# A change to a kernel

A Trainium2 kernel in raw Bass. Each change is traced through the code before it is run; then its result is given, and at the end why.

## The inputs

From the reference program:

~~~python
D_MODEL = 1024
BATCH = 1
SEQ = 256
DEPTH = 1
HEAD_DIM = 64
A_HEADS = 8
DIL_PATTERNS = ((128, 1), (512, 4), (2048, 16))
DIL_BLOCK = 128
B_HEADS = 8
B_KV_HEADS = 2
B_GROUP = B_HEADS // B_KV_HEADS
CMP_LEN = 32
CMP_STRIDE = 16
CMP_HIDDEN = 128
SEL_BLOCK = 64
SEL_TOPN = 16
SEL_Q_CHUNK = 64
CMP_OVERLAP = (1.0, 2.0, 2.0, 2.0, 1.0)
WIN_LEN = 512
WIN_BLOCK = 128
N_BRANCH = 3
REL_BUCKETS = 32
REL_MAX_DIST = 2048
N_HEADS_TOTAL = A_HEADS + B_HEADS
FFN_HIDDEN = ((-(-8 * D_MODEL // 3)) + 255) // 256 * 256
RMS_EPS = 1e-6
A_WIDTH = A_HEADS * HEAD_DIM
B_WIDTH = B_HEADS * HEAD_DIM
KV_WIDTH = B_KV_HEADS * HEAD_DIM
GATE_WIDTH = B_HEADS * N_BRANCH
IN_SPLITS = (A_WIDTH, A_WIDTH, A_WIDTH, B_WIDTH, KV_WIDTH, KV_WIDTH, KV_WIDTH, KV_WIDTH, KV_WIDTH, KV_WIDTH, GATE_WIDTH)
IN_WIDTH = sum(IN_SPLITS)
SCALE = HEAD_DIM ** -0.5
DEPTH_2 = 2
GRID_W = 64
CTX_LEN = 256
ATT_HEADS = 8
ATT_HEAD_DIM = 64
ATT_QK_DIM = ATT_HEADS * 2 * ATT_HEAD_DIM
Q_BLOCK = 128
def setup_inputs(seed=0):
    out = dict(first_inputs(seed))
    for name, value in second_inputs(seed + 1).items():
        if name != "x":
            out[name + "_2"] = value
    return out
def setup_inputs(seed=0):
    import zlib
    import numpy as np
    out = dict(_drawn_inputs(seed))
    spreads = {}
    factors = {'norm1_g': 6.628,
     'rel_bias': 3.438,
     'cmp_k_b1': 8.0,
     'cmp_v_b1': 8.0,
     'norm2_g': 3.781,
     'norm_f_g': 2.703,
     'norm_mix_g_2': 3.022,
     'conv_b_2': 8.0,
     'ssd_d_2': 8.0,
     'ssd_norm_g_2': 5.019,
     'lambda_q1_2': 3.237,
     'lambda_k1_2': 8.0,
     'lambda_q2_2': 6.235,
     'lambda_k2_2': 7.09,
     'attn_subln_g_2': 6.591}
    for name, (base, spread) in spreads.items():
        noise = np.random.default_rng([zlib.crc32(name.encode()), seed]).standard_normal(out[name].shape)
        drawn = base * np.exp(spread * noise) if base else spread * noise
        out[name] = jnp.asarray(drawn.astype(out[name].dtype))
    for name, factor in factors.items():
        out[name] = (out[name] * factor).astype(out[name].dtype)
    return out
~~~

## The kernel

This version passes the check below. Parts that the changes do not touch are left out, as marked.

~~~python
import math
from contextlib import ExitStack
import numpy as np
import concourse.bass as bass
from concourse import mybir
S = 256
T = 512
D = 1024
P = 128
KC = D // P
HD = 64
NEG = -1.0e30
EPS = 1e-6
FFN1 = 2816
FC1 = FFN1 // P
FFC = 4 * D // P
NG = 8
DI = 2048
QKV = 1024
SSD_Z = 3 * QKV
SSD_X = SSD_Z + DI
SSD_B = SSD_X + DI
SSD_C = SSD_B + 1024
SSD_DT = SSD_C + 1024
GATE_A = SSD_DT + 64
GATE_S = GATE_A + D
SLOTS = 10
LINE = 383
C_ID, C_UP, C_LO, C_ONE, C_PERM = 0, 128, 256, 384, 512
C_COS, C_SIN, C_CMP, C_SEL = 640, 896, 1152, 1182
C_END = 1184
PARAM_ROWS = {
# ... lines 33 to 38 left out
PARAM_SIZE = [116, 96, 96, 96, 96, 96]
PHASES = ["setup", "bias", "norm1", "A", "B", "wout1", "norm2", "ffn1", "down1", "normf1"]
# ... lines 41 to 43 left out
NORMS = ["norm1", "norm2", "normf1", "mixnorm0", "mlpnorm0", "mixnorm1", "mlpnorm1", "normend"]
ADA = {"ffn1": (0, 0, 8), "down1": (0, 8, 4), "f10": (1, 0, 8), "f20": (1, 8, 4)}
FWD = [2, 3, 0, 1]
BWD = [3, 2, 1, 0]
FRONT = ("x0", "x1", "B", "C", "z0", "z1")
YORDER = ([2, 3, 0, 1], [0, 1])
def state_parts(l):
    parts = []
    for i, ch in enumerate(YORDER[l]):
        for d, order in enumerate((FWD, BWD)):
            if order.index(ch):
                parts.append((i, d, order.index(ch)))
    return parts
def t5_buckets(dist):
    large = 16 + (np.log(np.maximum(dist, 1).astype(np.float32) / np.float32(16))
                  / math.log(2048 / 16) * 16).astype(np.int32)
    return np.where(dist < 16, dist, np.minimum(large, 31))
def constants():
# ... lines 62 to 86 left out
    lines = np.concatenate([np.tile(dilated, (8, 1)), np.tile(causal, (8, 1))]).astype(np.float32)
    return {"const": c, "onehot": hot, "lines": lines}
def span(at, n):
    return slice(at, at + n)
def chunked(w):
    return w.rearrange("(c p) n -> p c n", p=P)
# ... lines 93 to 97 left out
    def col(key, w, at, n=P, k0=0, k1=KC):
        tiles.append((key, [((0, k1 - k0, 0, n), w[:, k0:k1, at:at + n])]))
    def two(key, w, at0, at1):
        tiles.append((key, [((0, KC, 0, 64), w[:, :, at0:at0 + 64]), ((0, KC, 64, 64), w[:, :, at1:at1 + 64])]))
    def ada(l, u):
        w = chunked(a["ada_w_2"][l])
        for j in range(4):
            tiles.append((("ada", l, u, j), [(None, w[:, 2 * j:2 * j + 2, 512 * u:512 * u + 512])]))
# ... lines 106 to 165 left out
def softmax_units_a():
    units = []
    for h in range(2):
        for qt in range(2):
            units.append(dict(part=64 * h, q=qt * P, k0=0, nk=P * (qt + 1), head=h, qt=qt,
                              out=(64 * h, qt * P), first=True, last=True))
    return units
def softmax_units_b():
    units = []
    for r in range(4):
        for qt in range(2):
            for br in range(3):
                units.append(dict(part=64 * (r % 2), q=qt * P, k0=0, nk=15 if br == 0 else P * (qt + 1), head=r, qt=qt,
                                  branch=br, out=(64 * (r % 2), (r // 2) * S + qt * P), first=br == 0, last=br == 2))
    return units
def units_diff(layer):
    return [(h, qt, 0 if qt < 2 else S, T if qt < 2 else S) for h in range(8) for qt in range(2 if layer else 4)]
def build(nc, a, out):
    fp32 = mybir.dt.float32
    ALU = mybir.AluOpType
    ACT = mybir.ActivationFunctionType
    AX = mybir.AxisListType
# ... lines 188 to 194 left out
    cs_dram = nc.dram_tensor("cs_rows", [64, T], fp32, kind="Internal")
    line_dram = nc.dram_tensor("bias_lines", [16, LINE], fp32, kind="Internal")
    ctx = ExitStack()
    with ctx:
        def sb(name, shape):
            return ctx.enter_context(nc.sbuf_tensor(name, shape, fp32))
        def sem(name):
            return ctx.enter_context(nc.semaphore(name))
        hT = sb("hT", [P, KC, T])
        xnT = sb("xnT", [P, KC, T])
        W = sb("W", [P, SLOTS, KC, P])
        BIG = sb("BIG", [P, 16384])
        TMP = sb("TMP", [P, 13000])
# ... lines 208 to 216 left out
        PSA = ctx.enter_context(nc.psum_tensor("ps", [P, 8, 512], fp32))
        PS = [PSA[:, b, :] for b in range(8)]
# ... lines 219 to 222 left out
        SBANK = [0, 1, 7]
        DEPTH = len(SBANK)
# ... lines 225 to 248 left out
        yz, attT, mT = carve(BIG, (16, T), (KC, T), (KC, T))
        csb, ec, zs = carve(BIG[:, 8192:], (4, 2, 4, P), (4, 4, P), (2, 2, T))
        hid2, = carve(BIG, (FFC, T))
        (tabs, ssq, xs, xc, xcd, cbm, btm, mt, H, ysq) = carve(
            TMP, (4, 4, 64), (T,), (4, T), (2, 4, S), (2, 2, S), (2, 4, P), (T,), (4, 4, P), (2, 3, S), (2, T))
        dtw = carve(BIG[:, 4096:], (T,), (T,), (T,), (T,), (T,), (T,), (4, HD), (T,))
# ... lines 255 to 270 left out
            {k: sem(f"{k}_{x}") for k in ("A", "B", "att")}
            for x in ("scores", "max", "exp", "prob", "probT", "probTs", "value", "kept_out"))
        rnd = {k: sem(f"{k}_round") for k in ("A", "B")}
        kept = {k: sem(f"{k}_kept") for k in ("A", "B", "att")}
# ... lines 275 to 285 left out
        names = ("center", "conv", "xs", "gated", "tr", "btm", "xc", "xcd", "cbm", "states", "h", "skip",
                 "below", "mexp", "mready", "eexp", "ec", "ychunk", "y1", "ysq", "acc")
        ssd = {(l, x): sem(f"ssd{l}_{x}") for l in range(2) for x in names}
        csb_in = [sem(f"cs_broadcast{ch}") for ch in range(4)]
        out_t, out_e, out_d = sem("out_transposed"), sem("out_copied"), sem("out_stored")
        tiles_of = {"wout1": 8, "ffn1": 2 * FC1, "down1": 8}
# ... lines 292 to 299 left out
        def begin(eng, ph):
            if phase_no[ph]:
                eng.wait_ge(phase_done, 3 * phase_no[ph])
        def end(eng):
            eng.drain()
            eng.sem_inc(phase_done, 1)
        def made(eng, key):
            n = number[key]
            eng.wait_ge(slot_used[n % SLOTS], n // SLOTS + 1)
        def flat(v):
            return v.rearrange("p a b -> p (a b)")
        def wide_slot(s):
            return flat(W[:, s, :, :]).rearrange("p (k n) -> p k n", n=512)
        def wide(l):
            return S if l else T
        def segments(n):
            return [(0, 0, S)] + ([(1, S, T)] if n == T else [])
        def tap(l, g, t, k):
            return prmT[:, 2 + 2 * l + k // 3, span(32 * (k % 3) + (2 * g, 2 * g + 1, g + 16, g + 24)[t], 1)]
        block = ctx.enter_context(nc.Block())
        @block.sync
# ... lines 321 to 337 left out
        def _(pool):
# ... lines 339 to 341 left out
            def row(name, src):
                g, r = PARAM_ROWS[name]
                n = src.shape[0]
                pool.dma_start(rows[r:r + n, g, :], src).then_inc(in_rows, 16)
            def vec(v):
                return v.rearrange("(r p) -> r p", p=P)
# ... lines 348 to 374 left out
            for k, x in enumerate(("q1", "k1", "q2", "k2")):
                pool.dma_start(lamv[:, k, :], a[f"lambda_{x}_2"].rearrange("(o l) d -> o (l d)", o=1)
                               .to_broadcast([P, P])).then_inc(in_small, 16)
            begin(pool, "bias")
            pool.dma_start(onehot[0:32, :], a["onehot"]).then_inc(in_w, 16)
            pool.dma_start(lines_c, a["lines"]).then_inc(in_w, 16)
# ... lines 381 to 391 left out
            for l in range(2):
                pool.wait_ge(dt_dve, 9 * l + 7)
                pool.dma_start(cs_dram[:, :], dtw[7][0:64, :]).then_inc(cs_out, 16)
                pool.wait_ge(cs_out, 16 * (l + 1))
                order = YORDER[l]
                n_ch = len(order)
                parts = state_parts(l)
                R = lambda x, n: pool.wait_ge(ssd[l, x], n)
                def broadcast(g, i):
                    ch = order[i]
                    if g:
                        R("mexp", 2 * (n_ch * (g - 1) + i) + 2)
                        R("eexp", len(parts) * (g - 1) + max(k for k, part in enumerate(parts) if part[0] == i) + 1)
                    for d in range(2):
                        pool.dma_start(csb[:, ch, d, :, :], bass.AP(
                            tensor=cs_dram, offset=(g * 4 + 32 * d) * T + ch * P, ap=[[0, P], [T, 4], [1, P]]))\
                            .then_inc(csb_in[ch], 16)
                for i in range(n_ch):
                    broadcast(0, i)
                for g in range(NG):
                    for i, ch in enumerate(order):
                        for k, (place, d, _) in enumerate(parts):
                            if place == i:
# ... lines 415 to 431 left out
        def _(act):
            A = nc.scalar.activation
            def copy(dst, src):
                return A(dst, src, ACT.Copy)
            def squares(name, n):
                k = NORMS.index(name)
                begin(act, name)
                for c in range(KC):
                    A(xnT[:, c, 0:n], hT[:, c, 0:n], ACT.Square).then_inc(n_sq, 1)
                act.wait_ge(n_ms, k + 1)
                A(rb[:, 0:n], rb[:, 0:n], ACT.Sqrt).then_inc(n_rt, 1)
            def shifted(name, l, which, n):
                squares(name, n)
                k = NORMS.index(name)
                for c in range(KC):
                    act.wait_ge(n_x, 8 * k + c + 1)
                    for m, lo, hi in segments(n):
                        A(xnT[:, c, lo:hi], xnT[:, c, lo:hi], ACT.Identity, bias=modc[:, l, 24 * which + c, m:m + 1])
                end(act)
            def soft(name, i, n_units, u, w, pbuf, ptbuf, src, scale, colt):
                base = i * n_units
                act.wait_ge(u_mx[name], base + (w + 1))
                A(pbuf[:, w % DEPTH, 0:u["nk"]], src, ACT.Exp, bias=colt[:, w % DEPTH, 0:1], scale=scale,
                  accum_out=colt[:, w % DEPTH, 1:2]).then_inc(u_ex[name], 1)
            def soft_t(name, i, n_units, u, w, ptbuf):
                act.wait_ge(u_tp[name], i * n_units + (w + 1))
                nk = u["nk"]
                if nk < P:
                    copy(ptbuf[0:nk, w % DEPTH, 0:P], PS[2][0:nk, 0:P]).then_inc(u_pt[name], 1)
                else:
                    copy(ptbuf[:, w % DEPTH, 0:nk], PS[2][:, 0:nk]).then_inc(u_pt[name], 1)
            def soft_all(name, i, src_of, scale, pbuf, ptbuf, colt):
                us = units[name]
                ahead = DEPTH - 1
                for w in range(len(us) + ahead):
                    if w < len(us):
                        soft(name, i, len(us), us[w], w, pbuf, ptbuf, src_of(us[w], w), scale, colt)
                    if w >= ahead:
                        soft_t(name, i, len(us), us[w - ahead], w - ahead, ptbuf)
# ... lines 471 to 481 left out
            act.wait_ge(in_small, 16 * 13)
            A(small[0:64, 2:4], small[0:64, 2:4], ACT.Exp)
            act.wait_ge(set_s, 1)
            A(small[:, 12:16], small[:, 8:12], ACT.Exp).then_inc(set_s, 1)
            end(act)
            begin(act, "bias")
            end(act)
            squares("norm1", S)
# ... lines 490 to 498 left out
                act.sem_inc(rnd["A"], 1)
            end(act)
            begin(act, "B")
            for g in range(2):
# ... lines 503 to 509 left out
                for n, prm in enumerate(("kb1", "vb1")):
                    col = PARAM_ROWS[prm][1]
                    act.wait_ge(cmp_s, g * 4 + (n + 1))
                    A(hidc[:, n, :], PS[3 * n][:, 0:15], ACT.Gelu_apprx_tanh,
                      bias=prmT[:, 0, col:col + 1]).then_inc(cmp_e, 1)
                act.wait_ge(cmp_s, g * 4 + 4)
                copy(kcmp[:, :], PS[1][:, 0:15]).then_inc(cmp_e, 1)
# ... lines 517 to 536 left out
            for l in range(2):
# ... lines 538 to 542 left out
                xb, ax, e, den, z, w2, tot, csr = dtw
                order = YORDER[l]
                n_ch = len(order)
                parts = state_parts(l)
                R = lambda x, n: act.wait_ge(ssd[l, x], n)
                def wide_of(t):
                    return T if t < 3 else n_tok
                def center(g, t):
                    made(act, ("ssd", l, g, FRONT[t]))
                    if g:
                        R("tr", 3 * g)
                        if t < 2:
                            R("skip", 2 * (g - 1) + t + 1)
                        if t == 3:
                            R("ec", len(parts) * g)
                    n = wide_of(t)
                    A(xs[:, t, 0:n], PS[t % 2][:, 0:n], ACT.Copy, scale=tap(l, g, t, 2)).then_inc(ssd[l, "center"], 1)
                def activated(g, t):
                    R("conv", 4 * g + t + 1)
                    n = wide_of(t)
                    A(xs[:, t, 0:n], xs[:, t, 0:n], ACT.Silu, bias=tap(l, g, t, 5)).then_inc(ssd[l, "xs"], 1)
                def gated(g, t):
                    made(act, ("ssd", l, g, f"z{t}"))
                    if g >= 2:
                        R("y1", 2 * (g - 2) + 2)
                    A(zs[:, g % 2, t, 0:n_tok], PS[t][:, 0:n_tok], ACT.Silu).then_inc(ssd[l, "gated"], 1)
                def decays(g, i):
                    ch = order[i]
                    act.wait_ge(csb_in[ch], 32 * (8 * l * (ch < 2) + g + 1))
                    c = n_ch * g + i
                    if c >= 2:
                        R("ychunk", c - 1)
                    for d in range(2):
                        for h in range(4):
                            last = A(mt[:, (2 * c + d) % 4, h, :], csb[:, ch, d, h, :], ACT.Relu, scale=-1.0,
                                     bias=tabs[:, 2, ch, span(g * 4 + 32 * d + h, 1)])
                        last.then_inc(ssd[l, "below"], 1)
                    for d in range(2):
                        R("below", 2 * c + d + 1)
                        m = mt[:, (2 * c + d) % 4, :, :]
                        A(m, m, ACT.Exp, scale=-1.0).then_inc(ssd[l, "mexp"], 1)
                    for k, (place, d, _) in enumerate(parts):
                        if place == i:
                            n = len(parts) * g + k
                            if n >= 4:
                                R("ychunk", n_ch * ((n - 4) // len(parts)) + parts[(n - 4) % len(parts)][0] + 1)
                            A(ec[:, n % 4, :, :], csb[:, ch, d, :, :], ACT.Exp).then_inc(ssd[l, "eexp"], 1)
                def finish(g):
                    for t in range(2):
                        R("y1", 2 * g + t + 1)
                        if g:
                            R("acc", 2 * g - 1)
                        y = yz[:, 2 * g + t, 0:n_tok]
                        A(ysq[:, t, 0:n_tok], y, ACT.Square).then_inc(ssd[l, "ysq"], 1)
                        A(y, y, ACT.Copy, scale=prmT[:, 0, span(64 + 16 * l + 2 * g + t, 1)])
                act.wait_ge(dt_dve, 9 * l + 1)
                A(e[0:64, :], ax[0:64, :], ACT.Exp, scale=-1.0).then_inc(dt_act, 1)
                center(0, 0)
                center(0, 1)
                act.wait_ge(dt_pe, 6 * l + 2)
                copy(flat(tabs[:, 0, :, :]), PS[5][:, 0:256]).then_inc(dt_act, 1)
                act.wait_ge(dt_pe, 6 * l + 3)
                copy(flat(tot), PS[6][:, 0:256]).then_inc(dt_act, 1)
                center(0, 2)
                act.wait_ge(dt_pe, 6 * l + 6)
                A(flat(tabs[:, 3, :, :]), PS[3][:, 0:256], ACT.Exp).then_inc(dt_act, 1)
                act.wait_ge(dt_dve, 9 * l + 8)
                act.drain()
                A(tabs[:, 1, :, :], tabs[:, 1, :, :], ACT.Exp).then_inc(dt_act, 1)
                center(0, 3)
                for t in range(4):
                    activated(0, t)
                for t in range(2):
                    gated(0, t)
                for g in range(NG):
                    more = g < NG - 1
                    R("tr", 3 * g + 1)
                    if g:
                        R("states", 3 * g)
                    copy(btm[:, :], PS[6][:, :]).then_inc(ssd[l, "btm"], 1)
                    decays(g, 0)
                    decays(g, 1)
                    R("xs", 4 * g + 2)
                    for t in range(2):
                        A(yz[:, 2 * g + t, 0:n_tok], xs[:, t, 0:n_tok], ACT.Copy,
                          scale=dcol[:, l, span(2 * g + t, 1)]).then_inc(ssd[l, "skip"], 1)
                    if more:
                        center(g + 1, 0)
                        center(g + 1, 1)
                    if l == 0:
                        decays(g, 2)
                    if more:
                        center(g + 1, 2)
                    if l == 0:
                        decays(g, 3)
                    if more:
                        center(g + 1, 3)
                        for t in range(4):
                            activated(g + 1, t)
                        for t in range(2):
                            gated(g + 1, t)
                    finish(g)
                end(act)
                name = f"att{l}"
                nq = n_tok // P
                us = units[name]
                begin(act, name)
                act.wait_ge(ssd_ms, l + 1)
                A(ssq[:, 0:n_tok], ssq[:, 0:n_tok], ACT.Sqrt).then_inc(ssd_rt, 1)
                def keep(h, t):
                    made(act, ("att", l, h, t))
                    if t == "q":
                        A(qk[:, h % 2, 0, 0:n_tok], PS[4][:, 0:n_tok], ACT.Copy, scale=HD ** -0.5).then_inc(kept["att"], 1)
                    elif t == "k":
                        copy(qk[:, h % 2, 1, :], PS[5][:, :]).then_inc(kept["att"], 1)
                    else:
                        if h >= 2:
                            act.wait_ge(u_pv["att"], 32 * l + (h - 1) * nq)
                        copy(flat(va[:, h % 2, :, :]), PS[4][:, :]).then_inc(kept["att"], 1)
                def prob_t(s):
                    nk = us[s][3]
                    act.wait_ge(u_tp["att"], 32 * l + s + 1)
                    if s >= 2:
                        act.wait_ge(u_pv["att"], 32 * l + s - 1)
                    copy(PTa[:, s % 2, 0:nk], PS[6][:, 0:nk]).then_inc(u_pt["att"], 1)
                def squares_of(s):
                    h, qt = us[s][0:2]
                    act.wait_ge(u_out["att"], 32 * l + s + 1)
                    if s:
                        act.wait_ge(o_sq, 32 * l + s)
                    A(junk[:, :], otm[:, qt, h, :], ACT.Square, accum_out=oss[:, qt, h:h + 1]).then_inc(o_sq, 1)
                for t in "qkv":
                    keep(0, t)
                for s, (h, qt, k0, nk) in enumerate(us):
# ... lines 677 to 680 left out
                    for c in range(2):
                        A(Pa[:, s % 2, c, 0:nk], PS[b + c][:, 0:nk], ACT.Exp, bias=cola[:, s % 4, c:c + 1],
                          accum_out=cola[:, s % 4, 2 + c:3 + c]).then_inc(u_ex["att"], 1)
                    if h < 7 and l == 1 and qt == 1:
# ... lines 685 to 713 left out
                for i in range(8):
                    b = g_before[f"f1{l}"]
                    for n in range(4):
                        made(act, (f"f1{l}", i, n))
                        act.wait_ge(g_free, i * 4 + (b + n + 1))
                        A(fr[:, n, 0:n_tok], PS[4 + n][:, 0:n_tok], ACT.Relu).then_inc(g_mid, 1)
                end(act)
                begin(act, f"f2{l}")
# ... lines 722 to 732 left out
        def _(pe):
            mm = nc.tensor.matmul
            def tile(key):
                n = number[key]
                pe.wait_ge(slot_full[n % SLOTS], full_at[n])
                return W[:, n % SLOTS, :, :]
            def give(last, key):
                last.then_inc(slot_used[number[key] % SLOTS], 1)
            def product(keys, dst, rhs, m=P, chunks=KC):
                k, total = 0, chunks
                for key in keys:
                    w = tile(key)
                    for c in range(min(KC, total - k)):
                        last = mm(dst, w[:, c, 0:m], rhs(k), start=k == 0, stop=k == total - 1)
                        k += 1
                    give(last, key)
                return last
            def token_major(key, dst, tiles, width):
                w = tile(key)
                for t in range(tiles):
                    for c in range(KC):
                        last = mm(dst(t), xnT[:, c, t * P:(t + 1) * P], w[:, c, 0:width],
                                  start=c == 0, stop=c == KC - 1)
                give(last, key)
                return last
            def ada_rows(l, u):
                n = 12 * l + u
                if n >= 2:
                    pe.wait_ge(ada_kept, n - 1)
                for j in range(4):
                    tile(("ada", l, u, j))
                    w = wide_slot(number["ada", l, u, j] % SLOTS)
                    for k in range(2):
                        c = 2 * j + k
                        g = 32 * (c % 4)
                        last = mm(PS[n % 2][g:g + 32, :], cact[:, c, :], w[:, k, :], start=c < 4, stop=c >= 4)
                    give(last, ("ada", l, u, j))
            def ada_columns(l, u):
                n = 12 * l + u
                pe.wait_ge(ada_kept, n + 1)
                if n >= 2:
                    pe.wait_ge(ada_added, n - 1)
                for t in range(4):
                    last = mm(PS[2][:, 8 * (n % 2) + 2 * t:8 * (n % 2) + 2 * t + 2], arow[:, n % 2, t * P:(t + 1) * P],
                              cst[:, C_SEL:C_SEL + 2], start=True, stop=True)
                last.then_inc(ada_cols, 1)
            def ada(ph, i):
                if ph in ADA:
                    l, first, n = ADA[ph]
                    if 0 < i <= n:
                        ada_columns(l, first + i - 1)
                    if i < n:
                        ada_rows(l, first + i)
            def norm(name, n):
                k = NORMS.index(name)
                begin(pe, name)
                for c in range(KC):
                    pe.wait_ge(n_sq, 8 * k + c + 1)
                    last = mm(PS[0][:, 0:n], ones, xnT[:, c, 0:n], start=c == 0, stop=c == KC - 1)
                last.then_inc(n_sum, 1)
                end(pe)
            def scores(name, i, u, w, qa, ka):
                n = len(units[name])
                if w >= DEPTH:
                    pe.wait_ge(u_ex[name], i * n + (w - DEPTH + 1))
                lo = u["part"]
                mm(PS[SBANK[w % DEPTH]][:, 0:u["nk"]], qa, ka, start=True, stop=True).then_inc(u_sc[name], 1)
            def values(name, i, u, w, pbuf, ptbuf, v, obank):
# ... lines 801 to 804 left out
                for kb in range(kbs):
                    r = min(nk, P)
                    last = nc.tensor.transpose(PS[2][0:r, kb * P:(kb + 1) * P], pbuf[:, w % DEPTH, kb * P:kb * P + r], ident)
                last.then_inc(u_tp[name], 1)
                pe.wait_ge(u_pt[name], i * n + (w + 1))
                part, col = u["out"]
                for kb in range(kbs):
                    r = min(nk, P)
                    last = mm(PS[obank][part:part + v(kb).shape[1], col:col + P], v(kb), ptbuf[0:r, w % DEPTH, kb * P:(kb + 1) * P],
                              start=u["first"] and kb == 0, stop=u["last"] and kb == kbs - 1)
                last.then_inc(u_pv[name], 1)
            def soft_all(name, i, qk_of, v_of, pbuf, ptbuf, obank, between={}):
                us = units[name]
                ahead = DEPTH - 1
                for w in range(ahead):
                    scores(name, i, us[w], w, *qk_of(us[w]))
                for w, u in enumerate(us):
                    if w + ahead < len(us):
                        scores(name, i, us[w + ahead], w + ahead, *qk_of(us[w + ahead]))
                    if w in between:
                        between[w]()
                    values(name, i, u, w, pbuf, ptbuf, v_of(u), obank)
# ... lines 827 to 842 left out
            end(pe)
            begin(pe, "bias")
            pe.wait_ge(in_w, 16 * 8)
            mm(PS[0][0:16, 0:LINE], small[0:32, 32:48], onehot[0:32, :], start=True, stop=True).then_inc(line_ps, 1)
# ... lines 847 to 850 left out
            def a_front(i):
                return [lambda: product([("A", i, 0)], PS[4][:, 0:S], x1), lambda: product([("A", i, 1)], PS[5][:, 0:S], x1),
                        lambda: token_major(("A", i, 2), lambda t: PS[6][:, t * P:(t + 1) * P], 2, P)]
            def a_back(i, more):
                pe.wait_ge(rnd["A"], i * 3 + 3)
                pe.wait_ge(kept["A"], i * 3 + 3)
                soft_all("A", i, lambda u: (q1[u["part"]:u["part"] + 64, 0, u["q"]:u["q"] + P],
                                            k1[u["part"]:u["part"] + 64, 0:u["nk"]]),
                         lambda u: (lambda kb: v1[:, kb, u["part"]:u["part"] + 64]), Pb, PT, 3,
                         dict(zip((0, 1, 2), a_front(i + 1))) if more else {})
                pe.drain()
                pe.sem_inc(rnd["A"], 1)
# ... lines 863 to 892 left out
                def operands(u):
                    q = q1[u["part"]:u["part"] + 64, u["head"] // 2, u["q"]:u["q"] + P]
                    return q, [kcmp, k1, k2][u["branch"]][u["part"]:u["part"] + 64, 0:u["nk"]]
                def vals(u):
                    br = u["branch"]
                    return (lambda kb: vcmp[0:15, :]) if br == 0 else (
                        lambda kb: v1[:, kb, 64 * (br - 1):64 * br])
# ... lines 900 to 903 left out
            def dense(ph, times, keys_of, dst, rhs, chunks=KC):
                begin(pe, ph)
                b = g_before[ph]
                n = len(keys_of(0))
                for i in range(times):
                    for t, keys in enumerate(keys_of(i)):
                        pe.wait_ge(g_free, i * n + (b + t + 5 - n))
                        product(keys, dst(t), rhs, chunks=chunks)
                    ada(ph, i)
                if ph in ADA and ADA[ph][2] == times:
                    ada(ph, times)
                end(pe)
            def single(ph):
                return lambda i: [[(ph, i, t)] for t in range(4)]
# ... lines 918 to 923 left out
            for l in range(2):
# ... lines 925 to 931 left out
                begin(pe, ph)
                order = YORDER[l]
                n_ch = len(order)
                parts = state_parts(l)
                R = lambda x, n: pe.wait_ge(ssd[l, x], n)
                def front(g, t):
                    if t >= 2:
                        R("conv", 4 * g + t - 1)
                    elif g:
                        R("gated", 2 * (g - 1) + t + 1)
                    n = T if t < 3 else nt
                    product([("ssd", l, g, FRONT[t])], PS[t % 2][:, 0:n], lambda k: xnT[:, k, 0:n])
                def turned(g):
# ... lines 945 to 949 left out
                    last.then_inc(ssd[l, "tr"], 1)
                    for ch in range(n_ch):
                        last = mm(PS[7][:, ch * P:(ch + 1) * P], xs[:, 2, ch * P:(ch + 1) * P],
                                  xs[:, 3, ch * P:(ch + 1) * P], start=True, stop=True)
# ... lines 954 to 975 left out
                def outputs(g, i):
                    ch = order[i]
                    R("mready", 2 * (n_ch * g + i) + 2)
                    here = [(k, d, n) for k, (place, d, n) in enumerate(parts) if place == i]
# ... lines 980 to 985 left out
                    for pair in range(2):
# ... lines 987 to 993 left out
                        for n, term in enumerate(terms):
                            for half, (lhs, rhs) in enumerate(term):
                                last = mm(PS[2 + pair][64 * half:64 * half + 64, ch * P:(ch + 1) * P], lhs, rhs,
                                          start=n == 0, stop=n == len(terms) - 1)
                    last.then_inc(ssd[l, "ychunk"], 1)
                xb, ax, e, den, z, w2, tot, csr = dtw
                product([("dt", l)], PS[4][0:64, :], xa, 64)
# ... lines 1001 to 1093 left out
                def scores(s):
                    h, qt, k0, nk = us[s]
                    if qt == 0:
                        pe.wait_ge(roped, 8 * l + h + 1)
                    if s >= 2:
                        pe.wait_ge(u_ex["att"], 64 * l + 2 * (s - 1))
                    for c in range(2):
                        last = mm(PS[2 * (s % 2) + c][:, 0:nk], qk[64 * c:64 * c + 64, h % 2, 0, qt * P:(qt + 1) * P],
                                  qk[64 * c:64 * c + 64, h % 2, 1, k0:k0 + nk], start=True, stop=True)
                    last.then_inc(u_sc["att"], 1)
                def turn(s):
                    nk = us[s][3]
                    pe.wait_ge(u_pn["att"], 32 * l + s + 1)
                    if s:
                        pe.wait_ge(u_pt["att"], 32 * l + s)
                    for kb in range(nk // P):
                        last = nc.tensor.transpose(PS[6][:, kb * P:(kb + 1) * P], Pa[:, s % 2, 0, kb * P:(kb + 1) * P], ident)
                    last.then_inc(u_tp["att"], 1)
                def values(s):
                    h, qt, k0, nk = us[s]
                    pe.wait_ge(u_pt["att"], 32 * l + s + 1)
                    if qt == 0:
                        pe.wait_ge(kept["att"], 24 * l + 3 * h + 3)
                    if s:
                        pe.wait_ge(u_out["att"], 32 * l + s)
                    for kb in range(nk // P):
                        last = mm(PS[7][:, qt * P:(qt + 1) * P], PTa[:, s % 2, kb * P:(kb + 1) * P],
                                  va[:, h % 2, k0 // P + kb, :], start=kb == 0, stop=kb == nk // P - 1)
                    last.then_inc(u_pv["att"], 1)
# ... lines 1123 to 1143 left out
                def gates(i):
                    for n, t in enumerate(("ga", "gs")):
                        if i >= 2:
                            pe.wait_ge(m_sig, 16 * l + 2 * (i - 2) + n + 1)
                        else:
                            pe.wait_ge(kept["att"], 24 * l + 24)
                            pe.wait_ge(rot_read, 8 * l + 8)
                            if i == 1:
                                pe.wait_ge(u_pt["att"], 32 * l + len(us))
                                pe.wait_ge(u_out["att"], 32 * l + len(us))
                        product([("merge", l, i, t)], PS[4 + 2 * (i % 2) + n][:, 0:nt], xn)
                def normed(qt):
                    pe.wait_ge(o_nm, 4 * l + qt + 1)
                    for half in range(2):
                        if qt >= 2:
                            pe.wait_ge(o_kept, 8 * l + 2 * (qt - 2) + half + 1)
                        for h in range(4):
                            last = nc.tensor.transpose(PS[2 * (qt % 2) + half][:, h * P:(h + 1) * P],
                                                       otm[:, qt, 4 * half + h, :], ident)
                        last.then_inc(o_tr, 1)
                def merged(i):
                    if i >= 2:
                        pe.wait_ge(m_done, 8 * l + i - 1)
                    else:
                        pe.wait_ge(o_kept, 8 * l + 2 * nq)
                    product([("merge", l, i, "ao")], PS[2 * (i % 2)][:, 0:nt], lambda k: attT[:, k, 0:nt])
                    product([("merge", l, i, "so0"), ("merge", l, i, "so1")], PS[2 * (i % 2) + 1][:, 0:nt],
                            lambda k: yz[:, k, 0:nt], chunks=16)
# ... lines 1172 to 1197 left out
        def _(dve):
            V = nc.vector
            def prm(name, n=1, k=0):
                g, r = PARAM_ROWS[name]
                return prmT[:, g, r + k:r + k + n]
# ... lines 1203 to 1276 left out
            dve.wait_ge(set_s, 2)
            V.tensor_tensor(small[:, 16:18], small[:, 14:16], small[:, 12:14], ALU.subtract)
            dve.wait_ge(set_e, 15)
            dve.drain()
            for l in range(2):
                init = 0.8 - 0.6 * math.exp(-0.3 * l)
                V.tensor_scalar(small[:, 20 + l:21 + l], small[:, 16 + l:17 + l], init, None, ALU.subtract)
                V.tensor_scalar(small[:, 24 + l:25 + l], prm(f"subln{l}"), 1.0 - init, None, ALU.mult)
            end(dve)
            begin(dve, "bias")
            dve.wait_ge(line_ps, 1)
            dve.wait_ge(in_w, 16 * 8)
# ... lines 1289 to 1293 left out
            def bias_table(head, u):
                return biasT[:, head, S - u["nk"]:S]
            begin(dve, "A")
            for i in range(4):
                dve.wait_ge(rnd["A"], i * 3 + 3)
                V.tensor_scalar(biasraw[:, 0:2, :], biasT[:, span(i * 2, 2), :], 1.0, None, ALU.mult)
                soft_all("A", i, Pb, cols, lambda u: biasraw[:, u["head"], S - u["nk"]:S], lambda u: None)
                dve.wait_ge(u_pv["A"], i * 4 + 4)
                V.tensor_scalar(mix1[:, span(i, 1), :], PS[3][:, 0:S].unsqueeze(1), 1.0, None, ALU.mult)
                dve.drain()
                dve.sem_inc(rnd["A"], 1)
            end(dve)
            begin(dve, "B")
            for g in range(2):
                dve.wait_ge(rnd["B"], g * 3 + 3)
                V.tensor_scalar(biasraw[:, 0:4, :], biasT[:, span(g * 4 + 8, 4), :], 1.0, None, ALU.mult)
                made(dve, ("B", g, 6))
                raw = PS[7][:, 0:S].rearrange("p (n l) -> p l n", l=16)
# ... lines 1312 to 1315 left out
                dve.wait_ge(kept["B"], g * 6 + 1)
                V.tensor_scalar(gsel[:, :, :], gate1[:, :, span(g * 12, 12)], 1.0, None, ALU.mult)
                dve.drain()
                soft_all("B", g, Pb, cols,
# ... lines 1320 to 1322 left out
                dve.wait_ge(u_pv["B"], g * 24 + 24)
                V.tensor_scalar(mix1[:, span(g * 2 + 4, 2), :], PS[3][:, :].rearrange("p (c t) -> p c t", c=2),
                                1.0, None, ALU.mult)
                dve.drain()
                dve.sem_inc(rnd["B"], 1)
            end(dve)
            def last_key(ph, i, n, t):
                return (ph, i, {"down1": 3 * t + 2, "f20": 4 * t + 3, "f21": 4 * t + 3}.get(ph, t))
            def residual(ph, times, n, n_tok, gate, l=0):
                begin(dve, ph)
                for i in range(times):
                    for t in range(n):
                        made(dve, last_key(ph, i, n, t))
                        for m, lo, hi in segments(n_tok):
                            h = hT[:, span(i * n + t, 1), lo:hi]
                            ps = PS[4 + t][:, lo:hi].unsqueeze(1)
                            if gate is None:
                                last = V.tensor_tensor(h, ps, h, ALU.add)
                            else:
                                last = V.scalar_tensor_tensor(out=h, in0=ps, scalar=modc[:, l, span(i * n + (gate + t), 1), m:m + 1]
                                                              .rearrange("p a b -> p (a b)"),
                                                              in1=h, op0=ALU.mult, op1=ALU.add)
# ... lines 1345 to 1351 left out
            for i in range(FC1 // 2):
                for n in range(2):
                    made(dve, ("ffn1", i, 2 * n + 1))
                    dve.wait_ge(g_mid, i * 2 + (n + 1))
                    V.tensor_tensor(hid1[:, span(i * 2 + n, 1), :], ffs[:, n, :].unsqueeze(1),
                                    PS[5 + 2 * n][:, 0:S].unsqueeze(1), ALU.mult).then_inc(g_free, 2)
                ada("ffn1", i)
# ... lines 1359 to 1362 left out
            for l in range(2):
# ... lines 1364 to 1403 left out
                V.tensor_scalar(r(ax), r(xb), small[0:64, 2 + l:3 + l], -1.0, ALU.mult, ALU.mult).then_inc(dt_dve, 1)
                order = YORDER[l]
                n_ch = len(order)
                R = lambda x, n: dve.wait_ge(ssd[l, x], n)
                def conv(g, t):
                    R("center", 4 * g + t + 1)
                    n = T if t < 3 else nt
                    acc = xs[:, t, 0:n].rearrange("p (s n) -> p s n", n=S)
                    raw = PS[t % 2][:, 0:n].rearrange("p (s n) -> p s n", n=S)
                    for k in (0, 1, 3, 4):
                        lo, hi = max(0, 2 - k), S - max(0, k - 2)
                        last = V.scalar_tensor_tensor(out=acc[:, :, lo:hi], in0=raw[:, :, lo + k - 2:hi + k - 2],
                                                      scalar=tap(l, g, t, k), in1=acc[:, :, lo:hi],
                                                      op0=ALU.mult, op1=ALU.add)
                        if k < 4:
                            dve.drain()
                    last.then_inc(ssd[l, "conv"], 1)
                def per_head(table, ch, d, g):
                    return tabs[:, table, ch, span(g * 4 + 32 * d, 4)].unsqueeze(2).to_broadcast([P, 4, HD])
                def decayed(g, step):
                    for d, chunks in enumerate((FWD, BWD)):
                        ch = chunks[step]
                        last = V.tensor_tensor(xcd[:, d, step % 2, :].rearrange("p (h e) -> p h e", e=HD),
                                               PS[4 + ch // 2][:, (ch % 2) * S:(ch % 2) * S + S]
                                               .rearrange("p (h e) -> p h e", e=HD), per_head(1, ch, d, g), ALU.mult)
                    last.then_inc(ssd[l, "xcd"], 1)
                def carried(g, step):
                    R("states", 3 * g + step + 1)
                    ps = PS[6 + step % 2][:, :].rearrange("p (d c) -> p d c", d=2)
                    if step == 0:
                        V.tensor_copy(H[:, :, 0, :], ps).then_inc(ssd[l, "h"], 1)
                        return
                    for d, chunks in enumerate((FWD, BWD)):
                        V.tensor_tensor(H[:, d, step, :].rearrange("p (h e) -> p h e", e=HD),
                                        H[:, d, step - 1, :].rearrange("p (h e) -> p h e", e=HD),
                                        per_head(3, chunks[step], d, g), ALU.mult)
                    dve.drain()
                    V.tensor_tensor(H[:, :, step, :], H[:, :, step, :], ps, ALU.add).then_inc(ssd[l, "h"], 1)
                def masked(g, i):
                    for d in range(2):
                        c = 2 * (n_ch * g + i) + d
                        R("mexp", c + 1)
                        V.tensor_tensor(mt[:, c % 4, :, :], mt[:, c % 4, :, :],
                                        cbm[:, d, order[i], :].unsqueeze(1).to_broadcast([P, 4, P]), ALU.mult)\
                            .then_inc(ssd[l, "mready"], 1)
                conv(0, 0)
                conv(0, 1)
                dve.wait_ge(dt_pe, 6 * l + 4)
                V.tensor_copy(r(csr), PS[7][0:64, :]).then_inc(dt_dve, 4)
                dve.wait_ge(dt_pe, 6 * l + 5)
                V.tensor_copy(tabs[:, 2, :, :], PS[2][:, 0:256].rearrange("p (c h) -> p c h", c=4))
                dve.wait_ge(dt_act, 5 * l + 4)
                dve.drain()
                V.tensor_tensor(tabs[:, 1, :, :], PS[3][:, 0:256].rearrange("p (c h) -> p c h", c=4), tabs[:, 2, :, :],
                                ALU.subtract).then_inc(dt_dve, 1)
                dve.wait_ge(dt_act, 5 * l + 5)
                V.tensor_tensor(tabs[:, 1, :, :], tabs[:, 1, :, :], tabs[:, 0, :, :], ALU.mult).then_inc(dt_dve, 1)
                conv(0, 2)
                conv(0, 3)
                for g in range(NG):
                    more = g < NG - 1
                    R("tr", 3 * g + 2)
                    dve.drain()
                    cb = PS[7][:, 0:nt].rearrange("p (c t) -> p c t", t=P)
                    for d, tri in enumerate((upper, lower)):
                        last = V.tensor_tensor(cbm[:, d, 0:n_ch, :], cb, tri.unsqueeze(1).to_broadcast([P, n_ch, P]), ALU.mult)
                    last.then_inc(ssd[l, "cbm"], 1)
                    R("tr", 3 * g + 3)
                    if g:
                        R("states", 3 * g)
                    decayed(g, 0)
                    decayed(g, 1)
                    if g:
                        R("ychunk", n_ch * g)
                    for d in range(2):
                        for b in range(n_ch // 2):
                            last = V.tensor_tensor(
                                xc[:, d, 2 * b:2 * b + 2, :].rearrange("p c (h e) -> p c h e", e=HD),
                                PS[4 + b][:, :].rearrange("p (c h e) -> p c h e", c=2, e=HD),
                                tabs[:, 0, 2 * b:2 * b + 2, span(g * 4 + 32 * d, 4)].unsqueeze(3)
                                .to_broadcast([P, 2, 4, HD]), ALU.mult)
                    last.then_inc(ssd[l, "xc"], 1)
                    if more:
                        conv(g + 1, 0)
                    carried(g, 0)
                    decayed(g, 2)
                    dve.drain()
                    carried(g, 1)
                    if more:
                        conv(g + 1, 1)
                    dve.drain()
                    carried(g, 2)
                    masked(g, 0)
                    if more:
                        conv(g + 1, 2)
                    masked(g, 1)
                    if l == 0:
                        masked(g, 2)
                    if more:
                        conv(g + 1, 3)
                    if l == 0:
                        masked(g, 3)
                    R("skip", 2 * g + 2)
                    R("gated", 2 * g + 2)
                    for t in range(2):
                        R("ychunk", n_ch * (g + 1))
                        y = yz[:, 2 * g + t, 0:nt]
                        V.tensor_tensor(y, y, PS[2 + t][:, 0:nt], ALU.add)
                    dve.drain()
                    for t in range(2):
                        y = yz[:, 2 * g + t, 0:nt]
                        V.tensor_tensor(y, y, zs[:, g % 2, t, 0:nt], ALU.mult).then_inc(ssd[l, "y1"], 1)
                dve.wait_ge(cs_out, 16 * (l + 1))
                end(dve)
                name = f"att{l}"
                nq = nt // P
                us = units[name]
                begin(dve, name)
                dve.wait_ge(ssd_sum, l + 1)
                V.tensor_scalar(ssq[:, 0:nt], PS[0][:, 0:nt], 1.0 / DI, EPS, ALU.mult, ALU.add).then_inc(ssd_ms, 1)
                dve.wait_ge(ssd_rt, l + 1)
                V.reciprocal(ssq[:, 0:nt], ssq[:, 0:nt])
                def rope(h):
                    cs = lambda c: cst[:, c:c + S].unsqueeze(1).to_broadcast([P, 2, S])
                    dve.wait_ge(rot, 8 * l + h + 1)
                    V.tensor_tensor(qkt[:, :, :], PS[5][:, :].rearrange("p (n t) -> p n t", n=2), cs(C_SIN), ALU.mult)\
                        .then_inc(rot_read, 1)
                    V.tensor_tensor(qk[:, h % 2, :, 0:S], qk[:, h % 2, :, 0:S], cs(C_COS), ALU.mult)
                    dve.drain()
                    V.tensor_tensor(qk[:, h % 2, :, 0:S], qk[:, h % 2, :, 0:S], qkt[:, :, :], ALU.add).then_inc(roped, 1)
                def out_of(s):
                    h, qt = us[s][0:2]
                    dve.wait_ge(u_pv["att"], 32 * l + s + 1)
                    V.tensor_scalar(otm[:, qt, h, :], PS[7][:, qt * P:(qt + 1) * P], cola[:, s % 4, 4:5], None, ALU.mult)\
                        .then_inc(u_out["att"], 1)
# ... lines 1539 to 1590 left out
                for i in range(8):
                    for n in range(4):
                        dve.wait_ge(g_mid, i * 4 + (mid + n + 1))
                        f = fr[:, n, 0:nt].unsqueeze(1)
                        V.tensor_tensor(hid2[:, span(i * 4 + n, 1), 0:nt], f, f, ALU.mult).then_inc(g_free, 1)
                    ada(f"f1{l}", i)
                ada(f"f1{l}", 8)
# ... lines 1598 to 1603 left out
NAMES = [
# ... lines 1605 to 1610 left out
def kernel(**inputs):
    import concourse.bacc as bacc
    from concourse.bass_utils import run_bass_kernel_spmd
    nc = bacc.Bacc("TRN2", target_bir_lowering=False, num_devices=1)
    arrays, aps = {}, {}
    for name, value in [(n, np.ascontiguousarray(inputs[n])) for n in NAMES] + list(constants().items()):
        arrays[f"in_{name}"] = value
        aps[name] = nc.dram_tensor(f"in_{name}", value.shape, mybir.dt.from_np(value.dtype), kind="ExternalInput").ap()
    out = nc.dram_tensor("out_0", (1, S, D), mybir.dt.float32, kind="ExternalOutput").ap()
    build(nc, aps, out)
    r = run_bass_kernel_spmd(nc, [arrays], core_ids=[0])
    return r.results[0]["out_0"]
~~~

## The check

Each version is built for the chip and then run in the instruction-level simulator with its race detector on. The run must end, and the outputs must be finite and agree with the reference within bounds. A version can fail by a data race, a semaphore race, a deadlock, NaN or inf, wrong values, a read of memory that it has not written, or a refusal by the build. The simulator fills memory that was never written with NaN and refuses most reads of bytes that still belong to an earlier tile.

## Change 1, to the kernel above

~~~diff
--- before.py
+++ after.py
@@ -568,19 +568,11 @@
                     A(zs[:, g % 2, t, 0:n_tok], PS[t][:, 0:n_tok], ACT.Silu).then_inc(ssd[l, "gated"], 1)
                 def decays(g, i):
                     ch = order[i]
-                    act.wait_ge(csb_in[ch], 32 * (8 * l * (ch < 2) + g + 1))
                     c = n_ch * g + i
-                    if c >= 2:
-                        R("ychunk", c - 1)
-                    for d in range(2):
-                        for h in range(4):
-                            last = A(mt[:, (2 * c + d) % 4, h, :], csb[:, ch, d, h, :], ACT.Relu, scale=-1.0,
-                                     bias=tabs[:, 2, ch, span(g * 4 + 32 * d + h, 1)])
-                        last.then_inc(ssd[l, "below"], 1)
                     for d in range(2):
                         R("below", 2 * c + d + 1)
                         m = mt[:, (2 * c + d) % 4, :, :]
-                        A(m, m, ACT.Exp, scale=-1.0).then_inc(ssd[l, "mexp"], 1)
+                        A(m, m, ACT.Exp).then_inc(ssd[l, "mexp"], 1)
                     for k, (place, d, _) in enumerate(parts):
                         if place == i:
                             n = len(parts) * g + k
@@ -1439,6 +1431,17 @@
                                         per_head(3, chunks[step], d, g), ALU.mult)
                     dve.drain()
                     V.tensor_tensor(H[:, :, step, :], H[:, :, step, :], ps, ALU.add).then_inc(ssd[l, "h"], 1)
+                def below(g, i):
+                    ch = order[i]
+                    dve.wait_ge(csb_in[ch], 32 * (8 * l * (ch < 2) + g + 1))
+                    c = n_ch * g + i
+                    if c >= 2:
+                        R("ychunk", c - 1)
+                    for d in range(2):
+                        for h in range(4):
+                            last = V.tensor_scalar(mt[:, (2 * c + d) % 4, h, :], csb[:, ch, d, h, :],
+                                                   tabs[:, 2, ch, span(g * 4 + 32 * d + h, 1)], 0.0, ALU.subtract, ALU.min)
+                        last.then_inc(ssd[l, "below"], 1)
                 def masked(g, i):
                     for d in range(2):
                         c = 2 * (n_ch * g + i) + d
@@ -1483,6 +1486,8 @@
                                 tabs[:, 0, 2 * b:2 * b + 2, span(g * 4 + 32 * d, 4)].unsqueeze(3)
                                 .to_broadcast([P, 2, 4, HD]), ALU.mult)
                     last.then_inc(ssd[l, "xc"], 1)
+                    below(g, 0)
+                    below(g, 1)
                     if more:
                         conv(g + 1, 0)
                     carried(g, 0)
@@ -1496,8 +1501,11 @@
                     masked(g, 0)
                     if more:
                         conv(g + 1, 2)
+                    if l == 0:
+                        below(g, 2)
                     masked(g, 1)
                     if l == 0:
+                        below(g, 3)
                         masked(g, 2)
                     if more:
                         conv(g + 1, 3)
~~~

### Trace

**Step 1, the diff in order.**
- ACT `decays`: drops the `csb_in[ch]` wait, the `ychunk` wait for c >= 2, and the eight Relu writes of `mt` with their two `below` increments. It keeps `R("below", 2 * c + d + 1)`. The Exp loses `scale=-1.0`.
- DVE gets `below(g, i)`: waits on `csb_in[ch]` and `ychunk`, eight `tensor_scalar` writes of `mt` from `csb` and `tabs[:, 2]`, and two `below` increments.
- DVE group loop: `below(g, 0)` and `below(g, 1)` come after the `xc` increment and before `conv(g + 1, 0)`.
- DVE group loop, l == 0: `below(g, 2)` comes after `conv(g + 1, 2)` and before `masked(g, 1)`. `below(g, 3)` comes after `masked(g, 1)` and before `masked(g, 2)`.

**Step 2, arithmetic.** Is the value the same? Before: Relu(-csb + tab), then Exp(-that), which is exp(min(csb - tab, 0)). Now: `ALU.subtract, ALU.min` with scalars tab and 0.0 gives min(csb - tab, 0), then a plain Exp. The values are equal up to rounding.

**Step 3, operand legality.** The output `mt[:, slot, h, :]` is [P, 128] fp32 in SBUF, and the input `csb[:, ch, d, h, :]` has the same shape. The first scalar is a `[P, 1]` pointer operand and the second an fp32 immediate. `tensor_scalar` takes these. All tensors start at partition 0, so no quadrant mismatch arises.

**Step 4, who wrote `tabs[:, 2]`.** DVE does, in `V.tensor_copy(tabs[:, 2, :, :], PS[2]...)`. The Trainium skill's Vector page warns that a per-partition scalar read straight after its same-engine producer can be stale. Here `dve.drain()` follows the copy, and several instructions and another drain stand before `below(0, 0)`. That closes it. ACT later changes `tabs[:, 1]`, a different table.

**Step 5, `csb` arrival and refill.** `broadcast` issues two DMAs of 16 each, so the first full value is 32. DVE waits for 32 * (0 + 0 + 1) = 32 at l = 0, g = 0, and for 256 at g = 7. At l = 1, channels 0 and 1 start at 32 * 9 = 288. These are the old thresholds.

ACT still reads `csb` for `ec` without its own wait. For c = 0 it first passes `below` >= 2, and DVE increments that only after passing `csb_in`. The order is transitive.

The refill waits `R("mexp", 2 * (n_ch * (g - 1) + i) + 2)`. `mexp` follows `below`, which follows DVE's read. `eexp` covers the ACT read. Both are closed.

**Step 6, `mt` reuse.** Chunk c uses slots (2c)%4 and (2c+1)%4: c = 0 uses 0, 1; c = 1 uses 2, 3; c = 2 uses 0, 1 again. For c = 2 DVE waits `ychunk` >= 1, meaning PE is done with chunk 0. ACT's Exp writes the slots after `below`, and `masked` reads them after `mexp`. No unordered access is visible.

**Step 7, waits at the first two calls.** `below(0, 0)` and `below(0, 1)` have c < 2 and wait only for DMA. They raise `below` to 4. ACT runs `decays(0, 0)` with thresholds 1, 2 and `decays(0, 1)` with 3, 4. At g = 1, `below(1, 0)` wants `ychunk` >= 3 and `below(1, 1)` wants 4, both covered by DVE's own preceding `R("ychunk", n_ch * g)` = 4. These placements add no cycle.

**Step 8, the interleaving at l = 0.** Does ACT's program order agree with DVE's new one? For g = 0, ACT has:
- `decays(0, 0)`, `decays(0, 1)`, two `skip` writes
- `center(1, 0)`, `center(1, 1)`: four centers of group 0 plus these make `center` = 6
- `decays(0, 2)`: c = 2, `R("below", 5)`
- `center(1, 2)`: would make `center` = 7

DVE has:
- `below(0, 0)`, `below(0, 1)`: `below` = 4
- `conv(1, 0)` waits `center` >= 5, `conv(1, 1)` waits 6, both reachable
- `masked(0, 0)` waits `mexp` up to 2, reachable
- `conv(1, 2)`: `R("center", 4 * 1 + 2 + 1)` = 7
- `below(0, 2)`: would raise `below` to 5 and 6

ACT stands at `below` >= 5 with the value 4. The fifth increment comes only from `below(0, 2)`, which DVE issues after `conv(1, 2)`. DVE stands at `center` >= 7 with the value 6. The seventh comes only from `center(1, 2)`, which ACT issues after `decays(0, 2)`. Each queue runs in order, and ScalarE and VectorE do no reordering (the Trainium skill's TensorE page calls both strict FIFO). The cycle is complete.

**Step 9, can anything break the cycle?** Other increments of `below` would have to exist; the sole old one was removed from ACT, and its semaphore is used here only by `decays` and the new function. `center` is incremented only in `center(g, t)`. The guards are true: `more` holds for g = 0, and `l == 0` holds in the first layer. In the old code ACT made `below` itself, so `decays(0, 2)` needed only `csb_in` >= 32 and `ychunk` >= 1, with `masked(0, 0)` ahead of `conv(1, 2)` on DVE. That is why the same `center` placement did not block before. PE cannot help, since neither count is its own. Its left-out lines (`states`, `outputs`, `turned`) do not affect the result.

**Step 10, the remaining places.** `below(0, 3)` waits `ychunk` >= 2 after `masked(0, 1)` has supplied chunk 1; whether PE reaches `outputs` there rests partly on left-out lines, but it is never met. At l = 1 only chunks 0 and 1 exist, both early, with no such cycle. At g = 7 of l = 0 `more` is false, so the cycle would be absent, but g = 0 already stops.

**Step 11, weighing.** Arithmetic, operands, `csb` ordering and `mt` slots hold on the printed lines. The ACT/DVE cycle in group 0 of layer 0 is certain on every schedule: ACT waits `below` >= 5 at 4, DVE waits `center` >= 7 at 6. No race is seen before that point, so the forecast is a hang.

Verdict before the run: it deadlocks (chance of passing: 2 in 100).

### Result

The version deadlocked.

~~~text
DeadlockException: Deadlock detected!
simulate(): machine quiescent with 12 timeline(s) still parked — deadlock:
  Core 0: DVE waits for ACT, ACT waits for DVE.
  Core 0: DVE is stuck at I-14158 (TensorScalarPtr, kernel.py:1407): ssd0_center (Sem195) is 6 and must be >= 7. ACT I-2285 (Activation, kernel.py:559) would add 1, but comes 5 instructions after I-2278, where ACT is stuck; 25 more instructions would add to it.
  Core 0: ACT is stuck at I-2278 (Activation, kernel.py:575): ssd0_below (Sem207) is 4 and must be >= 5. DVE I-14170 (TensorScalarPtr, kernel.py:1442) would add 1, but comes 11 instructions after I-14158, where DVE is stuck; 59 more instructions would add to it.
  Core 0: SP is stuck at I-391 (DMACopy, kernel.py:332): slot_used0 (Sem110) is 16 and must be >= 17. PE I-6460 (Matmult, kernel.py:738) would add 1, but comes 21 instruc
~~~

## Trying a fix

Step 8 found it: DVE in `conv(1, 2)` needs `ssd0_center` 7 and has 6; ACT in `decays(0, 2)` needs `ssd0_below` 5 and has 4. A repair must issue `below(g, 2)` before `conv(g + 1, 2)`, yet after `masked(g, 0)`, which its `ychunk` wait needs.

~~~diff
--- before.py
+++ after.py
@@ -1500,8 +1500,8 @@
                     carried(g, 2)
                     masked(g, 0)
+                    if l == 0:
+                        below(g, 2)
                     if more:
                         conv(g + 1, 2)
-                    if l == 0:
-                        below(g, 2)
                     masked(g, 1)
                     if l == 0:
~~~

`below(g, 2)` now waits only for `csb_in` and the `ychunk` that `masked(g, 0)` feeds, so ACT passes `decays(g, 2)` and reaches `center(g + 1, 2)`. `below(g, 3)` already precedes `conv(g + 1, 3)` and follows `masked(g, 1)`. The risk is the left-out PE order: the old ACT order already required these `ychunk` counts before the same centers, so a new cycle is unlikely. Slots and thresholds are unchanged. Chance of passing: 92 in 100.

The patched version passed the check.

The run confirms that moving `below(g, 2)` ahead of `conv(g + 1, 2)` removes the wait in the simulator, with the left-out PE order in place; the patched version was not run on a chip. The patch cures the fault and keeps the whole change. It puts DVE's wait for `ychunk` and the eight `tensor_scalar` writes ahead of `conv(g + 1, 2)`. In the original kernel `conv(g + 1, 2)` already came after that `ychunk` count and the eight Relu writes, since it waits for `center(g + 1, 2)`, which ACT issues after `decays(g, 2)`. The try's "must" is too strong: the cycle has a second side, ACT's order of `decays(g, 2)` before `center(g + 1, 2)`.

## Why change 1 failed

The rule comes from the code's wait counts together with the Trainium skill's TensorE page, which calls ScalarE and VectorE queues strict FIFO. By that, a chip would hang too (not run).

In the original kernel ACT wrote the Relu and raised `below` itself. `decays(0, 2)` then had no direct wait on DVE. Its `ychunk` wait leads back to DVE because PE's `outputs` waits for `mready`, which `masked(0, 0)` raises ahead of `conv(1, 2)`.

The trace in hindsight. The forecast was right. Step 8 decided it, by laying ACT's order beside DVE's at g = 0 and reaching the two counts that the message prints. Step 9 rests on printed increments only; the message supports it, naming ACT as the next adder to `center` and DVE as the next adder to `below`. Step 10 left open whether PE supplies `ychunk` for `below(0, 3)`, which rests partly on left-out lines of `outputs`; the failing run never got there, but the patched version keeps that call in place and passed, so it settles the doubt for the simulator. The `csb` and `mt` closings of steps 5 and 6 are likewise borne out there.

To carry over. When a producer step moves from the consuming engine to another in-order engine, write both engines' issue orders side by side for one full trip, and check that no chain of waits leads back to its own start, including waits on semaphores that the change does not touch, such as `center` here.
